# A change to a kernel

A Trainium2 kernel in Tile. Each change is traced through the code before it is run; then its result is given, and at the end why.

## The inputs

From the reference program:

~~~python
D_MODEL = 1024
BATCH = 1
SEQ = 512
DEPTH = 2
MEM_LEN = 256
D_FF = 2816
FFN_RES = 0.5
EPS = 1e-6
MIX_W = D_MODEL
CONV_W = D_MODEL // 4
CONV_LEN = 3
HG_HEAD_DIM = 64
HG_W = 3 * D_MODEL // 8
HG_HEADS = HG_W // HG_HEAD_DIM
HG_EXP_CLIP = 80.0
RW_HEAD_DIM = 64
RW_W = MIX_W - CONV_W - HG_W
RW_HEADS = RW_W // RW_HEAD_DIM
RW_DECAY_RANK = 64
RW_A_RANK = 64
RW_G_RANK = 128
RW_PROJ = 3 * RW_W + RW_DECAY_RANK + RW_A_RANK + RW_G_RANK
RW_SPLITS = (RW_W, 2 * RW_W, 3 * RW_W, 3 * RW_W + RW_DECAY_RANK, 3 * RW_W + RW_DECAY_RANK + RW_A_RANK)
RW_DECAY_SCALE = 0.606531
RW_GN_EPS = 64e-5
CONV_PROJ = 3 * CONV_W
HG_PROJ = 4 * HG_W
IN_W = CONV_PROJ + HG_PROJ + RW_PROJ
CHUNK = 64
XA_HEADS = 4
XA_HEAD_DIM = D_MODEL // XA_HEADS
kernel_name = 'hybrid_conv_hgrn2_rwkv7_macaron_memxattn'
_drawn_inputs = setup_inputs
def setup_inputs(seed: int = 0) -> dict:
    key = jax.random.key(seed)
    ks = iter(jax.random.split(key, 40))
    nrm = lambda shape, scale: jax.random.normal(next(ks), shape, jnp.float32) * scale
    gain = lambda shape: 1.0 + nrm(shape, 0.02)
    L, D = DEPTH, D_MODEL
    return {
        'x': nrm((BATCH, SEQ, D), 1.0),
        'mem': nrm((BATCH, MEM_LEN, D), 1.0),
        'ffn1_norm': gain((L, D)),
        'ffn1_w_in': nrm((L, D, 2 * D_FF), D ** -0.5),
        'ffn1_w_out': nrm((L, D_FF, D), D_FF ** -0.5),
        'mix_norm': gain((L, D)),
        'w_mix_in': nrm((L, D, IN_W), D ** -0.5),
        'w_mix_out': nrm((L, MIX_W, D), MIX_W ** -0.5),
        'conv_w': nrm((L, CONV_LEN, CONV_W), CONV_LEN ** -0.5),
        'conv_b': nrm((L, CONV_W), 0.02),
        'hgrn_lb_logits': nrm((L, HG_W), 0.1),
        'hgrn_norm': gain((L, HG_W)),
        'rwkv_mu': jax.random.uniform(next(ks), (L, RW_PROJ), jnp.float32),
        'rwkv_w0': nrm((L, RW_W), 0.5),
        'rwkv_w2': nrm((L, RW_DECAY_RANK, RW_W), RW_DECAY_RANK ** -0.5),
        'rwkv_a0': nrm((L, RW_W), 0.1),
        'rwkv_a2': nrm((L, RW_A_RANK, RW_W), RW_A_RANK ** -0.5),
        'rwkv_g2': nrm((L, RW_G_RANK, RW_W), RW_G_RANK ** -0.5),
        'rwkv_k_k': 0.85 + nrm((L, RW_W), 0.05),
        'rwkv_k_a': 1.0 + nrm((L, RW_W), 0.05),
        'rwkv_r_k': nrm((L, RW_HEADS, RW_HEAD_DIM), 0.1),
        'rwkv_ln_w': gain((L, RW_W)),
        'rwkv_ln_b': nrm((L, RW_W), 0.02),
        'xattn_norm': gain((L, D)),
        'mem_norm': gain((L, D)),
        'xattn_wq': nrm((L, D, D), D ** -0.5),
        'xattn_wkv': nrm((L, D, 2 * D), D ** -0.5),
        'xattn_wo': nrm((L, D, D), D ** -0.5),
        'ffn2_norm': gain((L, D)),
        'ffn2_w_in': nrm((L, D, 2 * D_FF), D ** -0.5),
        'ffn2_w_out': nrm((L, D_FF, D), D_FF ** -0.5),
        'final_norm': gain((D,)),
    }
def setup_inputs(seed=0):
    import zlib
    import numpy as np
    out = dict(_drawn_inputs(seed))
    spreads = {}
    factors = {'ffn1_norm': 3.542,
     'conv_b': 4.554,
     'hgrn_lb_logits': 8.0,
     'hgrn_norm': 6.198,
     'rwkv_a0': 2.974,
     'rwkv_k_k': 8.0,
     'rwkv_ln_w': 7.092,
     'rwkv_ln_b': 6.776,
     'xattn_norm': 8.0,
     'mem_norm': 8.0,
     'ffn2_norm': 5.441,
     'final_norm': 2.901}
    for name, (base, spread) in spreads.items():
        noise = np.random.default_rng([zlib.crc32(name.encode()), seed]).standard_normal(out[name].shape)
        drawn = base * np.exp(spread * noise) if base else spread * noise
        out[name] = jnp.asarray(drawn.astype(out[name].dtype))
    for name, factor in factors.items():
        out[name] = (out[name] * factor).astype(out[name].dtype)
    return out
~~~

## The kernel

This version passes the check below. Parts that the changes do not touch are left out, as marked.

~~~python
from collections import deque
from contextlib import ExitStack
import numpy as np
import concourse.bass as bass
import concourse.tile as tile
from concourse import mybir
from concourse._compat import with_exitstack
F32 = mybir.dt.float32
F32R = mybir.dt.float32r
I32 = mybir.dt.int32
AF = mybir.ActivationFunctionType
ALU = mybir.AluOpType
AX = mybir.AxisListType
PSUM = bass.MemoryType.PSUM
P = 128
T = 512
D = 1024
ND = D // P
# ... lines 19 to 23 left out
C = 64
H = C // 2
NC_ = T // C
# ... lines 27 to 48 left out
def shape_constants():
    s = np.arange(P)[:, None] % C
    t = np.arange(C)[None, :]
    ident = np.eye(P)
# ... lines 53 to 58 left out
    parts = [ident, ones, blk, smask] + lev + [scan]
    return np.ascontiguousarray(np.concatenate(parts, axis=1).astype(np.float32))
C_ID, C_ONE, C_BLK, C_SM = 0, 128, 256, 384
# ... lines 62 to 64 left out
class Slots:
# ... lines 66 to 80 left out
    def put(self, *ts):
        for t in ts:
            i, _ = self.held.pop(id(t))
            self.free.append(i)
# ... lines 85 to 90 left out
class Clock:
# ... lines 92 to 94 left out
        self.mode = None
# ... lines 96 to 106 left out
    def box(x):
# ... lines 108 to 112 left out
    def when(self, x, write=False, own=False):
        a, b, lo, hi = self.box(x)
# ... lines 115 to 126 left out
    def tile(self, pool, shape, dt, name, bufs):
        t = pool.tile(shape, dt, name=name, tag=name, bufs=bufs)
        names = self.names.setdefault(name, [])
        names.append(t.name)
# ... lines 131 to 133 left out
    def use(self, x, t, write):
        a, b, lo, hi = self.box(x)
        old = self.buf.get(self.key(x), [])
        if write:
            old = [r for r in old if not (a <= r[0] and r[1] <= b and lo <= r[2] and r[3] <= hi)]
            old.append((a, b, lo, hi, t, 0.0))
# ... lines 140 to 162 left out
    def note(self, engine, op, args, kw, ins=None):
# ... lines 164 to 166 left out
        if op == "copy_predicated":
            reads.append(aps[0])
# ... lines 169 to 174 left out
        elif op == "dma_start":
            size = aps[0].size() * 4
            first = t
            if engine in self.queue:
                self.queue[engine].append((t, len(self.queue[engine]), ins))
            t = self.fit("DMA", t + 2.0, size / 300e3)
        else:
# ... lines 182 to 185 left out
            if engine in self.queue:
                self.queue[engine].append((first, len(self.queue[engine]), ins))
        for x in outs:
            if self.key(x) in self.fresh:
                self.fresh.remove(self.key(x))
                self.buf[self.key(x)].append((0, INF, 0, INF, first, 0.0))
# ... lines 192 to 195 left out
    def matmul(self, op, ins, kw):
        w, x = ins[0], ins[1]
        rows = w.partition_size()
        cols = w.free_size() if op == "matmul" else rows
        mode = (rows, cols)
        n = x.free_size()
        t = 0.1 if mode != self.mode else 0.0
        self.mode = mode
        if op == "transpose":
            return t + 0.108
        if x.dtype == F32R:
            return t + n / 2400 + 0.0135
        if n > 64 * 4:
            return t + 1.68e-3 * n
        k = 1.67e-3 * max(cols, n) / 2
        return t + (k if rows <= 64 else 2 * k)
# ... lines 212 to 230 left out
        clock, engine, name = self.parts
# ... lines 232 to 237 left out
class Banks:
# ... lines 239 to 244 left out
    def get(self, dt=F32):
        t = self.clock.tile(self.pool, self.shape, dt, self.name, self.n)
        self.names.append(t.name)
        return t
ROOMS = (12, 14, 14)
def issue_in_order(tc, clock):
    dep = mybir.DependencyInfo(mybir.DependencyClass.NoSync, mybir.DependencyReason.DATA)
    for q in clock.queue.values():
        q = [x[2].ins for x in sorted(q, key=lambda x: x[:2])]
        for a, b in zip(q, q[1:]):
            tc.add_manual_dep(b, a.name, dep, reason="issue_in_order")
class Need:
    def __init__(self, *aps, keys=(), room=0, banks=(), ahead=0.0, spare=True):
        self.aps, self.keys, self.room, self.banks, self.ahead = aps, keys, room, banks, ahead
        self.spare = spare
@with_exitstack
def trunk(ctx: ExitStack, tc: tile.TileContext, a, out, parts=("ffn1", "mix", "xa", "ffn2"), dbg=None):
    nc = tc.nc
    clock = Clock()
    ve, se, gp = (Timed(clock, e, n) for e, n in ((nc.vector, "DVE"), (nc.scalar, "ACT"), (nc.gpsimd, "POOL")))
    sp = Timed(clock, nc.sync, "SP")
    class Pe:
        def matmul(self, *args, **kw):
            self.pin(nc.tensor.matmul(*args, **kw))
            clock.note("PE", "matmul", args, kw)
        def transpose(self, *args, **kw):
            self.pin(nc.tensor.transpose(*args, **kw))
            clock.note("PE", "transpose", args, kw)
        def pin(self, ins):
            tc.keep_in_program_order(ins)
    te = Pe()
# ... lines 276 to 282 left out
    psml = ctx.enter_context(tc.tile_pool(name="psml", bufs=3, space=PSUM))
# ... lines 284 to 286 left out
    smalls = Banks(clock, psml, [P, T], "pm", 3)
    serials = Banks(clock, pser, [P, T], "pt", 2)
    wst, whi, wlo = (Banks(clock, wpool, [P, 1024], n, k) for n, k in (("wst", 2), ("whi", 3), ("wlo", 3)))
    big, small, serial = bigs.get, smalls.get, serials.get
# ... lines 291 to 316 left out
    ident = cst[:, C_ID:C_ID + P]
# ... lines 318 to 361 left out
    def load_w(src, cols, piece=1024, between=None):
        st, hi, lo = wst.get(), whi.get(F32R), wlo.get(F32R)
        for o in range(0, cols, piece):
            cs = slice(o, min(cols, o + piece))
            sp.dma_start(st[:, cs], src[:, cs])
            if between:
                between(o // piece)
            se.activation(hi[:, cs], st[:, cs], AF.Copy)
            ve.tensor_tensor(lo[:, cs], st[:, cs], f32(hi[:, cs]), op=ALU.subtract)
        return hi, lo
    class Weights:
        def __init__(self):
            self.plan = deque()
        def add(self, src, cols=1024):
            self.plan.append([src, cols, None])
        def ahead(self, n):
            for e in list(self.plan)[:n]:
                if e[2] is None:
                    e[2] = load_w(*e[:2])
        def take(self, src, cols):
            have, c, w = self.plan[0]
            assert (have.name, have.offset, c) == (src.name, src.offset, cols)
# ... lines 384 to 389 left out
    def mm3(ps, w, wl, x, xl, start, stop):
        te.matmul(ps, w, x, start=start, stop=False)
        te.matmul(ps, w, xl, start=False, stop=False)
        te.matmul(ps, wl, x, start=False, stop=stop)
    def group_steps(ps, w, xs):
        n = len(xs)
        for k, (xh, xl) in enumerate(xs):
            mm3(ps, w[0][:, k * P:(k + 1) * P], w[1][:, k * P:(k + 1) * P], xh, xl, k == 0, k == n - 1)
            yield
    def group(ps, src, cols, xs):
        for _ in group_steps(ps, W.take(src, cols), xs):
            pass
        W.ahead(AHEAD)
    class Fill:
# ... lines 404 to 407 left out
        def add(self, key, src, cols, steps, post=None, after=None, room=2, xs=()):
            self.q.append((key, src, cols, steps, post, after, room, xs))
        def product(self, key, src, cols, xs, post, room=2):
            box = []
            def steps(w):
                box.append(big())
                return group_steps(box[0], w, xs)
            self.add(key, src, cols, steps, lambda: post(box[0]), room=room, xs=xs)
        def ready(self):
# ... lines 417 to 420 left out
            after, room, xs = self.q[0][5:]
            if (after and after not in self.done) or len(sl.free) < room:
                return None
            W.ahead(AHEAD)
            return max([bigs.free_at()] + [clock.when(x) for y in [W.plan[0][2]] + list(xs[:3]) for x in y])
        def step(self):
            if self.cur is None:
                key, src, cols, steps, post = self.q.popleft()[:5]
                self.cur = (key, iter(steps(W.take(src, cols)) or ()), post)
# ... lines 430 to 443 left out
        def run(self, *gens, calm=()):
            todo = [[g, Need(), False] for g in gens] + [[g, Need(), True] for g in calm]
            def ready(n, spare):
                if any(k not in self.done for k in n.keys) or len(sl.free) < n.room + (spare if n.room else 0):
                    return None
                return max([clock.when(x) - n.ahead for x in n.aps] + [b.free_at(k) for b, k in n.banks], default=0.0)
            while todo:
# ... lines 451 to 455 left out
                if i is None:
# ... lines 457 to 460 left out
                    if first == INF:
                        assert fill is not None, ([(n.keys, n.room) for _, n, _ in todo], len(sl.free), list(sl.held))
# ... lines 463 to 481 left out
    def rms_sums(acc, n):
        k = n // P
        ps = small()
        for i in range(k):
            te.matmul(ps[:, i:i + 1], acc[:, i * P:(i + 1) * P], ones[:, 0:1], start=True, stop=True)
# ... lines 487 to 494 left out
    def rms_spread(r, n, dst):
        ps = small()
        for i in range(n // P):
            for u in range(2):
                te.matmul(ps[:, i * P:(i + 1) * P], r[u][:, i:i + 1].to_broadcast([P, P]), identr,
                          start=u == 0, stop=u == 1)
        se.copy(dst, ps[:, :n])
    class Norm:
# ... lines 503 to 507 left out
        def chunk(self, d):
# ... lines 509 to 516 left out
            if self.name is not None:
                self.x.append(split(h[d], col(self.l, self.name, d)))
            elif self.l is None:
                y = sl.get()
                se.activation(y, h[d], AF.Copy, scale=vec[:, L * VL + d:L * VL + d + 1])
                self.scaled.append(y)
# ... lines 523 to 547 left out
    def start(name, src):
        n = Norm(0, name)
        def load(i):
            for d in (2 * i, 2 * i + 1):
                sp.dma_start(h[d], a["xT"][:, d, :])
                n.x.append(split(h[d], col(0, name, d)))
# ... lines 554 to 558 left out
    def ffn(l, which, n, nxt, between=None):
# ... lines 560 to 562 left out
        def gated(pg, pu):
# ... lines 564 to 568 left out
            act.append(split(u1))
            sl.put(g1, u1)
        for f0, f1 in SLABS:
            act = []
            for f in range(f0, f1):
                if f in between:
                    between[f]()
                pg = big()
# ... lines 577 to 579 left out
                pu = small() if first else big()
                group(pu, w_in[l, NF + f], 1024, n.x)
                if f == 0 and "w" in between:
                    first = pg, pu
                    sp.dma_start(cst, a["cst"])
                    ve.tensor_copy(identr, ident)
# ... lines 586 to 593 left out
            for d in range(ND):
                po = big()
# ... lines 596 to 603 left out
    def c8(x):
        return x.rearrange("p (c t) -> p c t", t=C)
# ... lines 606 to 608 left out
    def part(x, i, u):
        return x.rearrange("p (n u t) -> p n u t", u=2, t=LEVELS[i])[:, :, u, :]
    def corner(x, js, cs, a_, b_):
        q = C // 2
        return x[js.start + a_ * q:js.start + a_ * q + q, cs.start + b_ * q:cs.start + b_ * q + q]
    def corners(dst, src, a_, b_):
        q = C // 2
        for j in range(2):
            r = slice(j * C + a_ * q, j * C + a_ * q + q)
            d, s = (c8(x)[r, :, b_ * q:b_ * q + q] for x in (dst, src))
# ... lines 619 to 622 left out
    def merge(dst, i, src):
        w = C // (2 * LEVELS[i])
        hl = LEVELS[i]
        m = part(lev(i), i, 1).rearrange("p (o n) t -> p o n t", o=1).to_broadcast([P, NC_, w, hl])
        def v(x):
            return x.rearrange("p (c n u t) -> p c n u t", c=NC_, u=2, t=hl)[:, :, :, 1, :]
        ve.copy_predicated(v(dst), m.bitcast(I32), v(src))
    def turned(x, low, dst):
        high = 1 - low
        hs = slice(high * C, high * C + C)
        for hf in range(2):
            ps = small()
            for w in range(4):
                c = 4 * hf + w
                if c < NC_ - 1:
                    te.transpose(ps[:, w * P:(w + 1) * P], x[:, c * C:c * C + P], ident)
                else:
                    te.transpose(ps[0:C, w * P:(w + 1) * P], x[:, c * C:], ident)
                    te.matmul(ps[C:P, w * P + high * C:w * P + high * C + C], x[hs, 0:C], ident[hs, hs],
                              start=True, stop=True)
            pv = ps.rearrange("p (c j e) -> p c j e", j=2, e=C)
            se.copy(dst(low, 4 * hf, 4 * hf + 4), pv[0:C, :, low, :])
            nw = 3 + (hf == 0)
            se.copy(dst(high, 4 * hf + 1, 4 * hf + 1 + nw), pv[C:P, 0:nw, high, :])
            if hf:
                se.copy(dst(high, 0, 1), pv[C:P, 3:4, high, :])
    def evac(n, ps):
        t = sl.get()
        ve.tensor_tensor(t, ps, n.rstd, op=ALU.mult)
        return t
    def head_sum(src):
        ps = small()
        te.matmul(ps, blk, src, start=True, stop=True)
# ... lines 656 to 659 left out
        se.activation(x, t, AF.Copy, scale=omu[:, l * 11 + i:l * 11 + i + 1])
# ... lines 661 to 663 left out
    def rw_inputs(l, n, st, p):
        UV, Z, lr, X = st["UV"], st["Z"], st["lr"], st["X"]
        cs = slice(p * P, (p + 1) * P)
        yield Need(keys=[(l, f"k{p}"), (l, "wa")], room=ROOMS[p], spare=False)
        k, wa = X[f"k{p}"], X["wa"]
        yield Need(wa, banks=[(smalls, 2)])
        ps = small()
        te.matmul(ps, lr[0:C, 0, cs], wa[0:C, :], start=True, stop=True)
        lw = sl.get()
        se.activation(lw, ps, AF.Sigmoid, bias=col(l, "rwkv_w0", p))
        ps = small()
        te.matmul(ps, lr[C:P, 0, cs], wa[C:P, :], start=True, stop=True)
        ag = sl.get()
        se.activation(ag, ps, AF.Sigmoid, bias=col(l, "rwkv_a0", p))
# ... lines 678 to 682 left out
        kk = sl.get()
        se.activation(kk, k, AF.Copy, scale=col(l, "rwkv_k_k", p))
        t0 = sl.get()
        se.activation(t0, kk, AF.Square)
        ep = sl.get()
        se.activation(ep, G, AF.Exp, scale=-DECAY)
        se.activation(G, G, AF.Exp, scale=DECAY)
        se.activation(lw, lw, AF.Exp, scale=-DECAY)
        yield Need(t0, banks=[(smalls, 1)])
        ps = head_sum(t0)
        ve.tensor_scalar(t0, ps, 1e-24, None, ALU.max)
        se.activation(t0, t0, AF.Ln)
        se.activation(t0, t0, AF.Exp, scale=-0.5)
        ve.tensor_tensor(kk, kk, t0, op=ALU.mult)
        se.activation(t0, ag, AF.Identity, scale=col(l, "rwkv_k_a", p), bias=omka[:, l * 3 + p:l * 3 + p + 1])
        ve.tensor_tensor(k, t0, k, op=ALU.mult)
        ve.tensor_tensor(ag, kk, ag, op=ALU.mult)
        pc = clock.tile(tiny, [P, NC_], F32, f"pc{p}", 1)
        ve.tensor_copy(pc, c8(ep)[:, :, C - 1])
        st["pc"].append(pc)
        yield Need(keys=[(l, f"r{p}")], room=4, spare=False)
        r = X[f"r{p}"]
        AR, BK, BKH, BKT = [], [], [], []
        for hf in range(2):
# ... lines 707 to 709 left out
            ve.scalar_tensor_tensor(arv[:, :, 0, :], c8(kk[:, tt]), -1.0, c8(lw[:, tt]), op0=ALU.mult, op1=ALU.mult)
            ve.tensor_tensor(arv[:, :, 1, :], c8(r[:, tt]), c8(ep[:, tt]), op=ALU.mult)
            bk = sl.get()
            bkv = bk.rearrange("p (c u t) -> p c u t", u=2, t=C)
            e = c8(G[:, tt])
            for j in range(2):
                js = half(j)
                ve.tensor_tensor(bkv[js, :, j, :], c8(ag[:, tt])[js], e[js], op=ALU.mult)
                ve.tensor_tensor(bkv[js, :, 1 - j, :], c8(k[:, tt])[js], e[js], op=ALU.mult)
            AR.append(ar)
            BK.append(bk)
            if hf == 0:
                yield Need(room=2, spare=False)
        sl.put(lw, ag, kk, G)
        yield Need(keys=[(l, f"v{p}")])
        v = X[f"v{p}"]
        yield Need(v, banks=[(smalls, 2)])
        turned(v, 1, lambda j, c0, c1: UV[C - j * C:P - j * C, c0:c1, 2 * p + j, :])
        yield Need(room=5, spare=False)
        MSa, MSr = [sl.get() for _ in range(2)], [sl.get() for _ in range(2)]
        for hf in range(2):
            yield Need(BK[hf], AR[hf], banks=[(smalls, 2)])
            bk, ar = BK[hf], AR[hf]
            pj = [small(), small()]
            for c in range(4):
                for j in range(2):
                    js = half(j)
                    te.matmul(pj[j][:, cols(c, P)], bk[js, cols(c, P)], ar[js, cols(c, P)], start=True, stop=True)
            for j in range(2):
                ps4 = pj[j].rearrange("p (c u t) -> p c u t", u=2, t=C)
                ve.tensor_tensor(c8(MSa[j])[:, 4 * hf:4 * hf + 4], ps4[:, :, 0, :], mask_bc(smask[:, 0:C], 4),
                                 op=ALU.mult)
                ve.tensor_tensor(c8(MSr[hf])[:, 4 * j:4 * j + 4], ps4[:, :, 1, :], mask_bc(smask[:, C:P], 4),
# ... lines 743 to 745 left out
            ve.tensor_tensor(bkh.rearrange("p (c t) -> p c t", t=P), bk.rearrange("p (c t) -> p c t", t=P),
                             c8(ep[:, tt])[:, :, C - 1:C].to_broadcast([P, 4, P]), op=ALU.mult)
            sl.put(bk)
            BKH.append(bkh)
        for hf in range(2):
            bkh = BKH[hf]
            yield Need(bkh, banks=[(smalls, 1)])
            ps = small()
            for c in range(4):
                te.transpose(ps[:, cols(c, P)], bkh[:, cols(c, P)], ident)
# ... lines 756 to 758 left out
            BKT.append(bkt)
        st["AR"].append(AR)
        st["BKT"].append(BKT)
        st["MSr"].append(MSr)
        st["MSa"].append(MSa)
        for j in range(2):
            for b in range(2):
                o = ((p * 2 + j) * 2 + b) * NC_
                sp.dma_start(blocks_of(st["Ad"], o), c8(MSa[j])[rows32(j, b), :, b * H:(b + 1) * H])
        ve.scalar_tensor_tensor(t0, r, col(l, "rwkv_r_k", p), k, op0=ALU.mult, op1=ALU.mult)
        yield Need(*MSa, UV, t0, banks=[(smalls, 2)], room=1)
        ps = small()
        for c in range(NC_):
            for j in range(2):
                te.matmul(ps[half(j), cols(c)], MSa[j][half(1 - j), cols(c)], UV[half(1 - j), c, 2 * p + j, :],
                          start=True, stop=True)
        se.activation(Z[:, :, p, :], c8(ps), AF.Copy)
        ps = head_sum(t0)
        bon = sl.get()
        ve.tensor_tensor(bon, ps, v, op=ALU.mult)
# ... lines 779 to 781 left out
    def half(j):
        return slice(j * C, j * C + C)
    def cols(c, w=C):
        return slice(c * w, (c + 1) * w)
    def rows32(j, b):
        return slice(j * C + b * H, j * C + (b + 1) * H)
    def blocks_of(d, o):
        return d[o:o + NC_, :].rearrange("c (s t) -> s c t", t=H)
    def rw_solve(l, st):
        Ad, Td, MSa = st["Ad"], st["Td"], st["MSa"]
        n = 12 * NC_
        yield Need(keys=[(l, f"in{p}") for p in range(3)], room=4)
# ... lines 794 to 813 left out
        yield Need(room=6)
        tps = [sl.get() for _ in range(3)]
        for p in range(3):
            gp.memset(tps[p], 0.0)
            for j in range(2):
                for b in range(2):
                    sp.dma_start(c8(tps[p])[rows32(j, b), :, b * H:(b + 1) * H],
                                      blocks_of(Td, ((p * 2 + j) * 2 + b) * NC_))
        yield Need(*tps, room=5)
        tns = []
        for p in range(3):
            tns.append(sl.get())
            ve.transpose(tns[p], tps[p])
        yield Need(*tns, banks=[(serials, 2)], room=2)
# ... lines 828 to 830 left out
        ps = [serial(), serial()]
        for p in range(3):
            for c in range(NC_):
                for j in range(2):
                    te.matmul(place(ps, p, c)[rows32(j, 1), :], corner(MSa[p][j], half(j), cols(c), 0, 1),
                              corner(tns[p], half(j), cols(c), 0, 0), start=True, stop=True)
# ... lines 837 to 841 left out
        yield Need(*X, banks=[(serials, 2)])
        ps = [serial(), serial()]
        for p in range(3):
            for c in range(NC_):
                for j in range(2):
                    te.matmul(place(ps, p, c)[rows32(j, 0), :], place(X, p, c)[rows32(j, 1), :],
                              corner(tps[p], half(j), cols(c), 1, 1), start=True, stop=True)
        for p in range(3):
            for j in range(2):
                src = ps[p // 2][rows32(j, 0), p % 2 * 256:p % 2 * 256 + 256].rearrange("q (c t) -> q c t", t=H)
                dst = c8(tps[p])[rows32(j, 0), :, H:]
# ... lines 853 to 859 left out
        st["TT"].extend(tps)
    def rw_chain(l, st):
# ... lines 862 to 868 left out
        S = None
        for c in range(NC_):
            hf, cl = divmod(c, 4)
            yield Need(S if c else TT[0], *TT, Z[:, c], banks=[(serials, 1)], room=1)
            pa = serial()
            if c:
                for hd, p, j in heads:
                    te.matmul(pa[half(j), cols(p)], AR[p][hf][half(j), cl * P:cl * P + C], S[half(j), p, :],
                              start=p == 0, stop=True, skip_group_check=True)
                for hd, p, j in heads:
                    te.matmul(pa[half(j), right(p)], S[half(j), p, :], AR[p][hf][half(j), cl * P + C:(cl + 1) * P],
# ... lines 880 to 882 left out
                yield Need(R[:, :w3], banks=[(serials, 1)])
            pu = serial()
            for hd, p, j in heads:
                te.matmul(pu[half(j), cols(p)], TT[p][half(j), cols(c)],
                          R[half(j), cols(p)] if c else Z[half(j), 0, p, :], start=True, stop=True)
# ... lines 888 to 891 left out
            ve.tensor_copy(uvc[half(0), :, 0, :], pu3[half(0)])
            se.activation(uvc[half(1), :, 1, :], pu3[half(1)], AF.Copy)
            yield Need(UV[:, c])
            if c < NC_ - 1:
                for hd, p, j in heads:
                    te.matmul(pu[half(j), right(p)], BKT[p][hf][:, cl * P + j * C:cl * P + j * C + C],
                              UV[:, c, hd, :], start=True, stop=True)
                S2 = clock.tile(tiny, [P, 3, C], F32, "rwS", 3)
                if S is None:
                    ve.tensor_copy(S2, v3(pu[:, w3:2 * w3]))
                else:
                    for p in range(3):
                        ve.scalar_tensor_tensor(S2[:, p, :], S[:, p, :], st["pc"][p][:, c:c + 1],
                                                pu[:, right(p)], op0=ALU.mult, op1=ALU.add)
            for hd, p, j in heads:
                te.matmul(pa[half(j), right(p)], UV[:, c, hd, :], MSr[p][hf][:, cols(4 * j + cl)],
                          start=c == 0 and p == 0, stop=True, skip_group_check=True)
            se.activation(Z[:, c], v3(pa[:, w3:2 * w3]), AF.Copy)
            if c < NC_ - 1:
                S = S2
# ... lines 912 to 915 left out
    def rw_post(l, st, ys):
        Z = st["Z"]
        yt = []
        yield Need(keys=[(l, "gd")], room=10)
        bon = [fetch(f"bon{p}") for p in range(3)]
        gd = fetch("gd")
        for p in range(3):
            yield Need(Z, banks=[(smalls, 1)])
            y = sl.get()
            ps = head_sum(Z[:, :, p, :])
            ve.scalar_tensor_tensor(c8(y), c8(ps), -1.0 / C, Z[:, :, p, :], op0=ALU.mult, op1=ALU.add)
            t = sl.get()
            se.activation(t, y, AF.Square)
            yt.append((y, t))
        for y, t in yt:
            yield Need(t, banks=[(smalls, 1)])
# ... lines 932 to 939 left out
        for p in range(3):
            y, t = yt[p]
            yield Need(y, gd, banks=[(smalls, 1)], room=2)
            ps = small()
            te.matmul(ps, st["lr"][:, 1, p * P:(p + 1) * P], gd, start=True, stop=True)
            ve.tensor_tensor(y, ps, y, op=ALU.mult)
            ys.append(split(y))
            sl.put(y, t, bon[p])
        sl.put(gd)
    def hg_gates(l, st, p):
        q, f, v, g = (fetch(f"{w}{p}") if p else st["X"][f"{w}{p}"] for w in ("hq", "hf", "hv", "hgate"))
        lb = lbt[:, l, p:p + 1]
        x, m, e1, e2 = sl.get(), sl.get(), sl.get(), sl.get()
        yield Need(f)
        ve.tensor_scalar(x, f, -1.0, 80.0, ALU.mult, ALU.min)
        ve.tensor_scalar(m, x, 0.5, 0.0, ALU.mult, ALU.max)
        se.activation(e2, f, AF.Abs)
        se.activation(e2, e2, AF.Exp, scale=-1.0)
        se.activation(e1, m, AF.Exp, scale=-1.0)
        yield Need()
        ve.tensor_tensor(x, x, m, op=ALU.subtract)
        se.activation(x, x, AF.Exp)
        ve.scalar_tensor_tensor(x, x, lb, e1, op0=ALU.mult, op1=ALU.add)
        se.activation(e2, e2, AF.Ln, bias=1.0)
        se.activation(x, x, AF.Ln)
        yield Need(x)
        ve.scalar_tensor_tensor(e1, f, 0.0, e2, op0=ALU.min, op1=ALU.subtract)
        ve.tensor_tensor(m, m, x, op=ALU.add)
        ve.tensor_tensor(m, m, e1, op=ALU.add)
        k = sl.get()
        ve.tensor_tensor(k, e1, f, op=ALU.subtract)
        se.activation(k, k, AF.Exp)
        se.activation(k, k, AF.Copy, scale=oml[:, l, p:p + 1])
        yield Need(m, room=1)
        b = sl.get()
        ve.tensor_tensor_scan(b, scanm, m, 0.0, op0=ALU.mult, op1=ALU.add)
        sl.put(x, m, e1, e2, f)
        b3 = c8(b)
        yield Need(b)
        kh = sl.get()
        ve.tensor_tensor(c8(kh), b3[:, :, C - 1:C].to_broadcast([P, NC_, C]), b3, op=ALU.subtract)
        se.activation(kh, kh, AF.Exp)
        ve.tensor_tensor(kh, k, kh, op=ALU.mult)
        dec = clock.tile(tiny, [P, NC_], F32, "dec", 4)
        se.activation(dec, b3[:, :, C - 1], AF.Exp)
        return q, k, v, g, b, kh, dec
    def hg_pair(l, st, p, ys):
        yield Need(keys=[(l, f"hg{p}")], room=11 if p else 7)
        q, k, v, g, b, kh, dec = yield from hg_gates(l, st, p)
        def tok(x):
            y = sl.get()
            turned(x, 0, lambda j, c0, c1: c8(y)[j * C:j * C + C, c0:c1, :])
            return y
        yield Need(v, banks=[(smalls, 2)], room=4)
        vT = tok(v)
        sl.put(v)
        def each():
            for c in range(NC_):
                for j in range(2):
                    yield c, half(j), cols(c)
        att = sl.get()
        att3 = c8(att)
        def scores(ks, qs, i):
            ps = small()
            for c, js, cs in each():
                if i == 6:
                    te.matmul(ps[js, cs], ks[js, cs], qs[js, cs], start=True, stop=True)
                elif i == 0:
                    te.matmul(corner(ps, js, cs, 0, 1), ks[js, cs][:, 0:C // 2], qs[js, cs][:, C // 2:],
                              start=True, stop=True)
                else:
                    te.matmul(part(ps[js, cs], i, 1), ks[js, cs], part(qs[js, cs], i, 1), start=True, stop=True)
            if i == 0:
                corners(att, ps, 0, 1)
            elif i == 6:
                ve.tensor_tensor(att3, c8(ps), mask_bc(lev(6), NC_), op=ALU.mult)
            else:
                merge(att, i, ps)
        def scaled(hl):
            def blocks(x):
                return x.rearrange("p (n u t) -> p n u t", u=2, t=hl)
            w = sl.get()
            bb, wb = blocks(b), blocks(w)
            ref = bb[:, :, 0, hl - 1:hl].to_broadcast([P, T // (2 * hl), hl])
            ve.tensor_tensor(wb[:, :, 0, :], ref, bb[:, :, 0, :], op=ALU.subtract)
            ve.tensor_tensor(wb[:, :, 1, :], bb[:, :, 1, :], ref, op=ALU.subtract)
            se.activation(w, w, AF.Exp)
            ve.tensor_tensor(wb[:, :, 0, :], blocks(k)[:, :, 0, :], wb[:, :, 0, :], op=ALU.mult)
            ve.tensor_tensor(wb[:, :, 1, :], blocks(q)[:, :, 1, :], wb[:, :, 1, :], op=ALU.mult)
            return w
        w = scaled(LEVELS[0])
        yield Need(k, q, banks=[(smalls, 1)])
        scores(k, q, 6)
        yield Need(kh, banks=[(smalls, 2)], room=2)
        khT = tok(kh)
        sl.put(kh)
        for i, hl in enumerate(LEVELS):
            w2 = scaled(LEVELS[i + 1]) if i + 1 < len(LEVELS) else None
            yield Need(w, banks=[(smalls, 1)], room=1)
            scores(w, w, i)
            sl.put(w)
            w = w2
            if i == 1:
                yield Need(khT, vT, banks=[(smalls, 1)], room=1)
                ps = small()
                for c, js, cs in each():
                    if c < NC_ - 1:
                        te.matmul(ps[js, cs], khT[js, cs], vT[js, cs], start=True, stop=True)
                sl.put(khT)
                S = sl.get()
                ve.tensor_copy(S[:, C:2 * C], ps[:, 0:C])
                for c in range(1, NC_ - 1):
                    ve.scalar_tensor_tensor(S[:, cols(c + 1)], S[:, cols(c)], dec[:, c:c + 1], ps[:, cols(c)],
                                            op0=ALU.mult, op1=ALU.add)
            if i == 4:
                sl.put(k)
                qh = sl.get()
                se.activation(qh, b, AF.Exp)
                ve.tensor_tensor(qh, q, qh, op=ALU.mult)
                sl.put(q, b)
        yield Need(att, S, qh, banks=[(smalls, 1)])
        ps = small()
        for c, js, cs in each():
            te.matmul(ps[js, cs], vT[js, cs], att[js, cs], start=True, stop=c == 0)
            if c:
                te.matmul(ps[js, cs], S[js, cs], qh[js, cs], start=False, stop=True)
        sl.put(vT, att, S, qh)
        o_ = sl.get()
        se.activation(o_, ps, AF.Copy)
        t = sl.get()
        se.activation(t, o_, AF.Square)
        yield Need(t, banks=[(smalls, 1)], room=2)
        ps = head_sum(t)
        se.activation(t, ps, AF.Ln, scale=1.0 / C, bias=eps_c)
        se.activation(t, t, AF.Exp, scale=-0.5)
        ve.tensor_tensor(o_, o_, g, op=ALU.mult)
        ve.tensor_tensor(o_, o_, t, op=ALU.mult)
        ys[p] = split(o_)
        sl.put(o_, t, g)
    def conv_in(l, n, i, X, ps):
        z = X[f"cz{i}"]
        ve.tensor_tensor(z, z, n.rstd, op=ALU.mult)
        ve.tensor_tensor(z, ps, z, op=ALU.mult)
        t = X[f"ct{i}"] = sl.get()
        ve.tensor_scalar(t, z, col(l, "conv_w", 4 + i), col(l, "conv_b", i), ALU.mult, ALU.add)
        ve.scalar_tensor_tensor(t[:, 1:], z[:, :T - 1], col(l, "conv_w", 2 + i), t[:, 1:], op0=ALU.mult, op1=ALU.add)
        ve.scalar_tensor_tensor(t[:, 2:], z[:, :T - 2], col(l, "conv_w", i), t[:, 2:], op0=ALU.mult, op1=ALU.add)
        ve.tensor_tensor(t, t, n.rstd, op=ALU.mult)
        sl.put(z)
    def conv_out(l, n, i, X, ps, ys):
        t = X[f"ct{i}"]
        ve.tensor_tensor(t, ps, t, op=ALU.mult)
        ys.append(split(t))
        sl.put(t)
    def mix(l, n, nxt):
        park()
        lr = clock.tile(cpool, [P, 2, 384], F32, "lr", 1)
        se.dma_start(lr, a["lowrank"][l])
        UV = clock.tile(cpool, [P, NC_, 6, C], F32, "UV", 1)
        Z = clock.tile(cpool, [P, NC_, 3, C], F32, "Z", 1)
        X = {}
        st = dict(AR=[], BKT=[], UV=UV, Z=Z, MSr=[], MSa=[], TT=[], pc=[], lr=lr, X=X)
        for w in ("Ad", "Td"):
            st[w] = clock.tile(dram, [12 * NC_, H * H], F32, w, 1)
        ya, yc, yb = [], [], [None] * 3
        def add(key, j, post):
            F.product((l, key), a["w_mix_in"][l, j], 1024, n.x, lambda ps: n.after(lambda: post(ps)))
        def add_rw(key, i, fn=None):
            def post(ps):
                X[key] = rw_shift(l, n, i, ps)
                if fn:
                    fn(X[key])
# ... lines 1112 to 1119 left out
            add(key, j, post)
        def add_hg(p):
            def gate(g):
                se.activation(g, g, AF.Silu)
                se.activation(g, g, AF.Copy, scale=col(l, "hgrn_norm", p))
                F.done.add((l, f"hg{p}"))
            add_plain(f"hf{p}", HG0 + 3 + p)
            add_plain(f"hv{p}", HG0 + 6 + p)
            add_plain(f"hq{p}", HG0 + p, lambda q: se.activation(q, q, AF.Silu))
            add_plain(f"hgate{p}", HG0 + 9 + p, gate)
        def add_conv(i, after=None):
            add_plain(f"cz{i}", 2 + i)
            add(f"cx{i}", 4 + i, lambda ps: conv_in(l, n, i, X, ps))
            add(f"cb{i}", i, lambda ps: (conv_out(l, n, i, X, ps, yc), after and after()))
        add_rw("wa", 9, lambda wa: se.activation(wa[0:C, :], wa[0:C, :], AF.Tanh))
        for p in range(3):
            add_rw(f"k{p}", 3 + p)
            add_rw(f"r{p}", p)
            add_rw(f"v{p}", 6 + p)
            if p == 2:
                add_hg(0)
        add_hg(1)
        add_hg(2)
        def gd_done(gd):
            se.activation(gd, gd, AF.Sigmoid)
            send("gd", gd)
        add_rw("gd", 10, gd_done)
        add_conv(0)
        add_conv(1, n.release)
        kv, mem_normed = mem_kv(l)
        def seq(*gens):
            for g in gens:
                yield from g
        def out(d, c0, c1, ys, last=False):
            def post(ps):
                ve.tensor_tensor(h[d], ps, h[d], op=ALU.add)
                if last:
                    nxt.chunk(d)
            F.product((l, f"o{c0}{d}"), a["w_mix_out"][l, d, :, c0 * P:c1 * P], (c1 - c0) * P, ys, post)
        def hgrn(p):
            yield from hg_pair(l, st, p, yb)
            if all(yb):
                for d in range(ND):
                    yield Need(room=3)
                    unpark(d)
                    out(d, 5, 8, yb)
        F.run(seq(rw_solve(l, st), rw_chain(l, st), rw_post(l, st, ya)), mem_normed(),
              calm=[rw_inputs(l, n, st, p) for p in range(3)] + [hgrn(p) for p in range(3)])
        ya += yc
        for d in range(ND):
            out(d, 0, 5, ya, True)
        F.finish()
        for x in ya + yb:
            sl.put(*x)
        return nxt, kv
    rmem = cpool.tile([P, MEM], F32, name="rmem", tag="rmem")
    def load_mem(i):
        m = sl.get()
        sp.dma_start(m, a["memT"][:, i * T:(i + 1) * T])
        return m
    mem = {}
    def mem_sums():
        acc = sl.get()
        for i in range(4):
            m = load_mem(i)
            se.activation(m if i else acc, m, AF.Square)
            if i:
                ve.tensor_tensor(acc, acc, m, op=ALU.add)
            sl.put(m)
        ve.tensor_tensor(acc[:, :MEM], acc[:, :MEM], acc[:, MEM:], op=ALU.add)
        mem["acc"] = acc
    def mem_rms():
        mem["r"] = rms_sums(mem["acc"], MEM)
        sl.put(mem["acc"])
    def mem_spread():
        rms_spread(mem["r"], MEM, rmem)
    def mem_kv(l):
        mn, mx = [], []
        def normed():
            yield Need(keys=[(l, "hv2")], room=12)
            for i in range(4):
                yield Need(room=6)
                m = load_mem(i)
                yield Need(m, room=5)
                for u in range(2):
                    x = m[:, u * MEM:(u + 1) * MEM]
                    ve.scalar_tensor_tensor(x, x, col(l, "mem_norm", 2 * i + u), rmem, op0=ALU.mult, op1=ALU.mult)
                mn.append(split(m))
                mx.extend(tuple(z[:, u * MEM:(u + 1) * MEM] for z in mn[i]) for u in range(2))
                sl.put(m)
            F.done.add((l, "xm"))
        kT, vv = [None] * XH, []
        def key_steps(hd, u, box):
            def steps(w):
                if not box:
                    box.append(big())
                return group_steps(box[0][:, u * MEM:(u + 1) * MEM], w, mx)
            return steps
        def value_steps(kp, box):
            def steps(w):
                if kp == 0:
                    box.extend((big(), big()))
                for kk in range(2):
                    kc = 2 * kp + kk
                    xh, xl = mx[kc]
                    for m in range(2):
                        mc = slice(m * P, (m + 1) * P)
                        wh, wl = w[0][:, kk * T:(kk + 1) * T], w[1][:, kk * T:(kk + 1) * T]
                        mm3(box[m], xh[:, mc], xl[:, mc], wh, wl, kc == 0, kc == ND - 1)
                        yield
            return steps
        def key_done(hd, box):
            kT[hd] = split(box[0])
        def value_done(box, free):
            vv.append([split(b) for b in box])
            if free:
                for x in mn:
                    sl.put(*x)
        def add_keys(hd, box):
            for u in range(2):
                F.add((l, f"xk{hd}"), a["xattn_wk"][l, 2 * hd + u], 1024, key_steps(hd, u, box),
                      u == 1 and (lambda: key_done(hd, box)), (l, "xm"), xs=mx)
        def add_values(e, box):
            for kp in range(4):
                F.add((l, f"xv{e}"), a["xattn_wv"][l, e, kp], 1024, value_steps(kp, box),
                      kp == 3 and (lambda: value_done(box, e == 1)))
        for hd in range(XH):
            add_keys(hd, [])
        for e in range(2):
            add_values(e, [])
        return (kT, vv), normed
    def xattn(l, n, nxt, kv):
        kT, vv = kv
        qs, os_ = [None] * ND, [None] * ND
        def add_q(j):
            def post(ps):
                qf = sl.get()
                ve.tensor_tensor(qf, ps, n.rstd, op=ALU.mult)
                qs[j] = split(qf)
                sl.put(qf)
                if j == ND - 1:
                    n.release()
            F.product((l, f"xq{j}"), a["xattn_wq"][l, j], 1024, n.x, lambda ps: n.after(lambda: post(ps)))
        def add_o(d, h0):
            def post(ps):
                ve.tensor_tensor(h[d], ps, h[d], op=ALU.add)
                if h0:
                    nxt.chunk(d)
            k = slice(4 * h0, 4 * h0 + 4)
            F.product((l, f"xo{h0}{d}"), a["xattn_wo"][l, d, :, 4 * h0 * P:4 * (h0 + 1) * P], 4 * P, os_[k], post)
        def head(hd):
            yield Need(keys=[(l, f"xq{2 * hd + 1}")])
            kh, kl = kT[hd]
            prs = []
            for tp in range(2):
                yield Need(*qs[2 * hd], *qs[2 * hd + 1], banks=[(smalls, 1)], room=1)
                ps = small()
                for ti in range(2):
                    tcs = slice((2 * tp + ti) * P, (2 * tp + ti + 1) * P)
                    for u in range(2):
                        qh, ql = qs[2 * hd + u]
                        us = slice(u * MEM, (u + 1) * MEM)
                        mm3(ps[:, ti * MEM:(ti + 1) * MEM], qh[:, tcs], ql[:, tcs], kh[:, us], kl[:, us],
# ... lines 1283 to 1295 left out
                prs.append(pr)
            sl.put(*kT[hd], *qs[2 * hd], *qs[2 * hd + 1])
            pT = []
            for m in range(2):
                yield Need(*prs, banks=[(serials, 1)], room=2)
                ps = serial()
                for t in range(4):
                    o = t % 2 * MEM + m * P
                    te.transpose(ps[:, t * P:(t + 1) * P], prs[t // 2][:, o:o + P], ident)
                pT.append(split(ps))
            sl.put(*prs)
            for u in range(2):
                e, eo = divmod(hd * MEM + u * P, T)
                yield Need(*pT[0], *pT[1], banks=[(bigs, 1)], room=2)
                ps = big()
                for m in range(2):
                    vh, vl = vv[e][m]
                    mm3(ps, vh[:, eo:eo + P], vl[:, eo:eo + P], pT[m][0], pT[m][1], m == 0, m == 1)
                os_[2 * hd + u] = split(ps)
            for x in pT:
                sl.put(*x)
        def heads(hd):
            yield from head(hd)
            ended.append(hd)
            if len(ended) > 1 and {0, 1} <= set(ended) and not queued:
                queued.append(1)
                for d in range(ND):
                    add_o(d, 0)
        ended, queued = [], []
        for j in range(ND):
            add_q(j)
        F.run(*[heads(hd) for hd in range(XH)])
        for x in vv[0] + vv[1]:
            sl.put(*x)
        for d in range(ND):
            add_o(d, 1)
        F.finish()
        for x in os_:
            sl.put(*x)
        return nxt
    def plan_ffn(l, which):
        w_in, w_out = a[f"ffn{which}_w_in"], a[f"ffn{which}_w_out"]
        for f0, f1 in SLABS:
            for f in range(f0, f1):
                W.add(w_in[l, f])
                W.add(w_in[l, NF + f])
            for d in range(ND):
                W.add(w_out[l, d, :, f0 * P:f1 * P], (f1 - f0) * P)
    def plan_mix(l):
        rw, hg = ([[b + i + p for i in o] for p in range(3)] for b, o in ((RW0, (3, 0, 6)), (HG0, (3, 6, 0, 9))))
        order = [RW0 + 9] + rw[0] + rw[1] + rw[2] + hg[0] + hg[1] + hg[2] + [RW0 + 10]
        for j in order + [i + j for i in range(2) for j in (2, 4, 0)]:
            W.add(a["w_mix_in"][l, j])
        for j in range(2 * XH):
            W.add(a["xattn_wk"][l, j])
        for e in range(2):
            for kp in range(4):
                W.add(a["xattn_wv"][l, e, kp])
        for c0, c1 in ((5, 8), (0, 5)):
            for d in range(ND):
                W.add(a["w_mix_out"][l, d, :, c0 * P:c1 * P], (c1 - c0) * P)
    def plan_xa(l):
        for d in range(ND):
            W.add(a["xattn_wq"][l, d])
        for h0 in range(2):
            for d in range(ND):
                W.add(a["xattn_wo"][l, d, :, 4 * h0 * P:4 * (h0 + 1) * P], 4 * P)
    steps = [(l, s) for l in range(L) for s in ("ffn1", "mix", "xa", "ffn2") if s in parts]
    norms = {"ffn1": "ffn1_norm", "mix": "mix_norm", "xa": "xattn_norm", "ffn2": "ffn2_norm"}
    plans = {"ffn1": lambda l: plan_ffn(l, 1), "mix": plan_mix, "xa": plan_xa, "ffn2": lambda l: plan_ffn(l, 2)}
    for l, s in steps:
        plans[s](l)
    n = start("ffn1_norm", a["ffn1_w_in"][0, 0])
    for i, (l, s) in enumerate(steps):
        nxt = Norm(steps[i + 1][0], norms[steps[i + 1][1]]) if i + 1 < len(steps) else Norm(None, None)
        if s == "ffn1":
            n = ffn(l, 1, n, nxt, {"w": True, 9: mem_sums, 11: mem_rms, 12: mem_spread} if l == 0 else {})
        elif s == "mix":
            n, kv = mix(l, n, nxt)
        elif s == "xa":
            n = xattn(l, n, nxt, kv)
        else:
            n = ffn(l, 2, n, nxt)
        for d in range(ND):
            dump(f"h_{l}_{s}_{d}", h[d])
    for d in range(ND):
        ve.tensor_tensor(n.scaled[d], n.scaled[d], n.rstd, op=ALU.mult)
        (sp if d % 2 else se).dma_start(out[:, d, :], n.scaled[d])
    issue_in_order(tc, clock)
    if dbg is not None and "low" in dbg:
        print("free slots at the least:", sl.low)
def _ktile(w, cols):
    l, k, n = w.shape
    return np.ascontiguousarray(
        w.reshape(l, k // P, P, n // cols, cols).transpose(0, 3, 2, 1, 4).reshape(l, n // cols, P, k // P * cols))
def _cols(v):
    return v.reshape(-1, P).T
def lay_out(i):
    i = {k: np.asarray(v) for k, v in i.items()}
    r = {}
    r["xT"] = np.ascontiguousarray(i["x"][0].T.reshape(ND, P, T).transpose(1, 0, 2))
    r["memT"] = np.ascontiguousarray(i["mem"][0].T.reshape(ND, P, MEM).transpose(1, 0, 2).reshape(P, ND * MEM))
    for w in (1, 2):
        r[f"ffn{w}_w_in"] = _ktile(i[f"ffn{w}_w_in"], P)
# ... lines 1400 to 1410 left out
    cols = []
    for l in range(L):
        for name, c in VCOLS:
            cols.append(_cols(i[name][l].reshape(c * P)))
    cols.append(_cols(i["final_norm"]))
    r["vec"] = np.ascontiguousarray(np.concatenate(cols, axis=1))
# ... lines 1417 to 1433 left out
~~~

## The check

Each version is built for the chip and then run in the instruction-level simulator with its race detector on. The run must end, and the outputs must be finite and agree with the reference within bounds. A version can fail by a data race, a semaphore race, a deadlock, NaN or inf, wrong values, a read of memory that it has not written, or a refusal by the build. The simulator fills memory that was never written with NaN and refuses most reads of bytes that still belong to an earlier tile. Tile gives a tile its slot at its first write; tiles of one tag take their slots in the order in which the code first writes them, while other ready work may be reordered; a deadlock over slots is found when the kernel is built.

## Change 1, to the kernel above

~~~diff
--- before.py
+++ after.py
@@ -988,27 +988,31 @@
         q, k, v, g, b, kh, dec = yield from hg_gates(l, st, p)
         def tok(x):
             y = sl.get()
-            turned(x, 0, lambda j, c0, c1: c8(y)[j * C:j * C + C, c0:c1, :])
+            ps = small()
+            for w in range(4):
+                te.transpose(ps[:, cols(w, P)], x[:, cols(w, P)], ident)
+            se.copy(y, ps)
             return y
-        yield Need(v, banks=[(smalls, 2)], room=4)
+        yield Need(v, banks=[(smalls, 1)], room=4)
         vT = tok(v)
         sl.put(v)
         def each():
-            for c in range(NC_):
-                for j in range(2):
-                    yield c, half(j), cols(c)
+            for u in range(2):
+                for w in range(NC_ // 2):
+                    for v in range(2):
+                        j = v ^ u
+                        yield 2 * w + v, (half(j), cols(2 * w + v)), (half(v), cols(2 * w + j))
         att = sl.get()
         att3 = c8(att)
         def scores(ks, qs, i):
             ps = small()
-            for c, js, cs in each():
+            for c, f, t in each():
                 if i == 6:
-                    te.matmul(ps[js, cs], ks[js, cs], qs[js, cs], start=True, stop=True)
+                    te.matmul(ps[t], ks[f], qs[f], start=True, stop=True)
                 elif i == 0:
-                    te.matmul(corner(ps, js, cs, 0, 1), ks[js, cs][:, 0:C // 2], qs[js, cs][:, C // 2:],
-                              start=True, stop=True)
+                    te.matmul(corner(ps, *t, 0, 1), ks[f][:, 0:C // 2], qs[f][:, C // 2:], start=True, stop=True)
                 else:
-                    te.matmul(part(ps[js, cs], i, 1), ks[js, cs], part(qs[js, cs], i, 1), start=True, stop=True)
+                    te.matmul(part(ps[t], i, 1), ks[f], part(qs[f], i, 1), start=True, stop=True)
             if i == 0:
                 corners(att, ps, 0, 1)
             elif i == 6:
@@ -1030,7 +1034,7 @@
         w = scaled(LEVELS[0])
         yield Need(k, q, banks=[(smalls, 1)])
         scores(k, q, 6)
-        yield Need(kh, banks=[(smalls, 2)], room=2)
+        yield Need(kh, banks=[(smalls, 1)], room=2)
         khT = tok(kh)
         sl.put(kh)
         for i, hl in enumerate(LEVELS):
@@ -1042,9 +1046,9 @@
             if i == 1:
                 yield Need(khT, vT, banks=[(smalls, 1)], room=1)
                 ps = small()
-                for c, js, cs in each():
+                for c, f, t in each():
                     if c < NC_ - 1:
-                        te.matmul(ps[js, cs], khT[js, cs], vT[js, cs], start=True, stop=True)
+                        te.matmul(ps[f], khT[t], vT[t], start=True, stop=True)
                 sl.put(khT)
                 S = sl.get()
                 ve.tensor_copy(S[:, C:2 * C], ps[:, 0:C])
@@ -1059,10 +1063,13 @@
                 sl.put(q, b)
         yield Need(att, S, qh, banks=[(smalls, 1)])
         ps = small()
-        for c, js, cs in each():
-            te.matmul(ps[js, cs], vT[js, cs], att[js, cs], start=True, stop=c == 0)
-            if c:
-                te.matmul(ps[js, cs], S[js, cs], qh[js, cs], start=False, stop=True)
+        blocks = list(each())
+        for two in zip(blocks[::2], blocks[1::2]):
+            for c, f, t in two:
+                te.matmul(ps[f], vT[t], att[t], start=True, stop=c == 0)
+            for c, f, t in two:
+                if c:
+                    te.matmul(ps[f], S[f], qh[f], start=False, stop=True)
         sl.put(vT, att, S, qh)
         o_ = sl.get()
         se.activation(o_, ps, AF.Copy)
~~~

### Trace

**Step 1, the hunks in order.**
- `tok`: two `small()` banks through `turned` become one bank with four 128x128 transposes and one `se.copy`. The new token layout puts chunk parity on the partition half.
- `Need(v, ...)` and `Need(kh, ...)`: smalls 2 become 1.
- `each()`: yields `c`, `f` (channel layout) and `t` (token layout), with `u` outermost.
- `scores`: writes `ps[t]` in one "pm" bank, reads `ks[f]`, `qs[f]`.
- State product at `i == 1`: writes `ps[f]`, reads `khT[t]`, `vT[t]`.
- Output product: pairs of blocks; first `vT[t]`, `att[t]`, then `S[f]`, `qh[f]`, both into `ps[f]`.
- No semaphore, DRAM tensor, tag or tile size changes.

**Step 2, does the token layout agree with `t`?** For `w`, `te.transpose(ps[:, cols(w, P)], x[:, cols(w, P)], ident)` turns tokens 128w..128w+127. Chunk 2w+v lands on partitions `half(v)`; channel 64j+e lands in column 128w+64j+e, which is `cols(2 * w + j)`.
- First trip (u=0, w=0, v=0): j=0, c=0, `f`=(0:64, 0:64), `t` the same.
- Middle trip (u=1, w=0, v=0): j=1, c=0, `f`=(64:128, 0:64), `t`=(0:64, 64:128). Head 1 of chunk 0 is there.
- Last trip (u=1, w=3, v=1): j=0, c=7, `f`=(0:64, 448:512), `t`=(64:128, 384:448). Correct.

The 16 trips cover every chunk and head once. All 512 columns of `ps` are written before `se.copy(y, ps)`, so nothing unwritten is copied.

**Step 3, names.** `v` and `w` inside `each` and `w` inside `tok` are locals of nested functions, so the outer `v` and `w = scaled(...)` are untouched. `f` and `t` become locals of the body; `t = sl.get()` comes after the last loop over `t`. `corner(ps, *t, 0, 1)` receives two slices with a `start`. These hold.

**Step 4, values of scores and masks.** `ps[t]` holds K-transposed times Q for one chunk and head. `mask_bc(lev(6), NC_)`, `merge` and `corners` treat both halves and all eight column blocks alike; the constants use `s = np.arange(P) % C`, the same for both halves. A permutation of blocks is harmless. Level 6 writes all of `att` before the partial merges. The merges read only the `part(..., 1)` columns, which the matmuls write.

**Step 5, state and output values.** `te.matmul(ps[f], khT[t], vT[t])` contracts the 64 tokens on `half(v)` and writes head j at `half(j)`, `cols(c)`. For c=7 nothing is written; the recurrence reads `cols(1)`..`cols(6)` and the copy reads `cols(0)`. Both operands of each matmul start on the same partition: `vT[t]`/`att[t]` at 64v, `S[f]`/`qh[f]` at 64j. `S` column block 0 is never read, since `if c:` guards it.

**Step 6, accumulation bits.** In the output loop the first pair is c=0 at `half(0)` and c=1 at `half(1)`. The Trainium skill's PSUM page says a first matmul clears bits over the bank times the quadrants it writes. The two starts touch quadrants 0-1 and 2-3, so neither clears the other, and c=1's second matmul then finds its bits set. The next pair opens only after both accumulations are issued. For u=1 the pair is (c=0, `half(1)`), (c=1, `half(0)`), again separate. In issue order the bits are right.

**Step 7, slots and banks.** `tok` holds one bank and releases it after the copy, within the lowered `banks=[(smalls, 1)]`. `sl.get()` comes as before under room 4 and 2. No new cycle appears over the three "pm" slots.

**Step 8, which row tiles write which quadrants?** The moving operand's start partition picks the row tile and the output's start picks the column tile. The old code used `js` for all three, so quadrants 0-1 were only ever written from rows 0-63, and quadrants 2-3 from rows 64-127. In the new `scores`, operands sit at 64j and output at 64v:
- u=0: (row 0 to partition 0), (row 64 to partition 64), repeated four times.
- u=1: (row 64 to partition 0), (row 0 to partition 64), repeated four times.

At the turn the order is A: c=6, row 0 to partitions 0-63; B: c=7, row 64 to 64-127; C: c=0, head 1, row 64 to 0-63. A and C come from different row tiles and enter the same bank and quadrants, with only B between. B shares its rows with C but nothing with A, so it does not hold C behind A.

**Step 9, is A ordered before C?** The matmuls are pinned by `tc.keep_in_program_order(ins)`, which gives issue order. The PSUM page reports that matmuls start and complete in order, yet that different row tiles may not access one bank at the same time, that software must synchronise them, and that two such writes into one bank and quadrant raise the collision error. In-order completion does not prevent overlap: the tensor engine page gives starts about 4 ns apart for different row tiles. No semaphore or other engine's access stands between A and C, and both belong to one `ps`, for which queue order alone remains. The suspicion stays open as a fault.

**Step 10, the output product.** In u=1, w=0 the order is: row 0 to `half(1)` (`vT[t]`, c=0), row 64 to `half(0)` (c=1), then c=0 skips its `S` term, then row 0 to `half(0)` (`S[f]`, c=1). The second and third are adjacent, from different row tiles, and hit the very same addresses: the third accumulates onto the second. From w=1 on: row 0 to `half(1)`, row 64 to `half(0)`, row 64 to `half(1)`, row 0 to `half(0)`; again each accumulation comes from the other row tile than its start. Pairing by `two` spaces them by one matmul but adds no wait. The state product has the turn of step 8 too.

**Step 11, other places.** Transposes use all 128 rows and have their own bank. `se.copy(y, ps)` depends on the tile as usual. Neither adds a hazard.

**Step 12, weighing.** Layout, masks, bits, names and slots all hold, so finite wrong values or NaN in program order are unlikely. What remains is one kind of fault: different row tiles writing one bank and quadrant of a single `ps` with only queue order, first met at the turn of `each()` in `scores(k, q, 6)` and sharpest in the output accumulation. The forecast is that the race detector reports this as a PSUM conflict. A pass would need the simulator to take queue order on the tensor engine as enough, which leaves real doubt.

Verdict before the run: it fails with a data race (chance of passing: 36 in 100).

### Result

The version failed with a data race.

~~~text
PsumBankConflict: PSUM bank conflict (core 0): PE WRITE(pm_3734) and the earlier PE WRITE(pm_3734) both use PSUM bank 4, partitions 0-31, and nothing orders them: the earlier instruction is PE instruction #2192 and engine PE is only synchronized with PE instructions through #2174. PSUM collision: two Tensor Engine matmuls from different row tiles (stationary operands at SBUF partitions 0 and 64, tiling mode 64x64) write the same PSUM bank quadrant (partitions 0-63 and 0-63) without ordering. The PE array runs different row tiles of one tiling mode concurrently; on trn2 this is NRT error 1004 (PSUM_COLLISION) at 4 or more fp32 columns per matmul and silently wrong sums at 1-2 columns.
Prior Instruction I-3741 :  PE Matmult out=[dt.float32@pm_3734_set+384:[[512, 64], [1, 64]]] in=[dt.float32@s50_222_3457_set+384:[[512, 64], [1, 64]], dt.float32@s9_236_3628_set+384:[[512, 64], [1, 64]]] start_tensor_calc=True stop_tensor_calc=True tile_size=(64, 64) tile_position=(0, 0) 
Current Instruction I-3743 :  PE Matmult out=[dt.float32@pm_3734_set+64:[[512, 64], [1, 64]]] in=[dt.float32@s50_222_3457_set+32768:[[512, 64], [1, 64]], dt.float32@s9_236_3628_set+32768:[[512, 64], [1, 64]]] start_tensor_calc=True stop_tensor_calc=True tile_size=(64, 64) tile_position=(64, 0) 
~~~

## Trying a fix

Steps 8 and 9 found it: `pm_3734` is the `ps` of `scores(k, q, 6)`, I-3741 and I-3743 are A and C, and bank 4 is written from row tiles 0 and 64. Per quadrant, each row tile needs its own bank, in step 10's products too.

~~~diff
--- before.py
+++ after.py
@@ -624,7 +624,7 @@
         w = C // (2 * LEVELS[i])
         hl = LEVELS[i]
-        m = part(lev(i), i, 1).rearrange("p (o n) t -> p o n t", o=1).to_broadcast([P, NC_, w, hl])
+        m = part(lev(i), i, 1).rearrange("p (o n) t -> p o n t", o=1).to_broadcast([P, NC_ // 2, w, hl])
         def v(x):
-            return x.rearrange("p (c n u t) -> p c n u t", c=NC_, u=2, t=hl)[:, :, :, 1, :]
+            return x.rearrange("p (c n u t) -> p c n u t", c=NC_ // 2, u=2, t=hl)[:, :, :, 1, :]
         ve.copy_predicated(v(dst), m.bitcast(I32), v(src))
     def turned(x, low, dst):
@@ -1002,22 +1002,24 @@
                     for v in range(2):
                         j = v ^ u
-                        yield 2 * w + v, (half(j), cols(2 * w + v)), (half(v), cols(2 * w + j))
+                        yield 2 * w + v, j, (half(j), cols(2 * w + v)), (half(v), cols(2 * w + j))
         att = sl.get()
-        att3 = c8(att)
         def scores(ks, qs, i):
-            ps = small()
-            for c, f, t in each():
+            pj = [small(), small()]
+            for c, j, f, t in each():
+                o = t[0], cols(c // 2)
                 if i == 6:
-                    te.matmul(ps[t], ks[f], qs[f], start=True, stop=True)
+                    te.matmul(pj[j][o], ks[f], qs[f], start=True, stop=True)
                 elif i == 0:
-                    te.matmul(corner(ps, *t, 0, 1), ks[f][:, 0:C // 2], qs[f][:, C // 2:], start=True, stop=True)
+                    te.matmul(corner(pj[j], *o, 0, 1), ks[f][:, 0:C // 2], qs[f][:, C // 2:], start=True, stop=True)
                 else:
-                    te.matmul(part(ps[t], i, 1), ks[f], part(qs[f], i, 1), start=True, stop=True)
-            if i == 0:
-                corners(att, ps, 0, 1)
-            elif i == 6:
-                ve.tensor_tensor(att3, c8(ps), mask_bc(lev(6), NC_), op=ALU.mult)
-            else:
-                merge(att, i, ps)
+                    te.matmul(part(pj[j][o], i, 1), ks[f], part(qs[f], i, 1), start=True, stop=True)
+            for j in range(2):
+                dst, src = att[:, cols(j, T // 2)], pj[j][:, 0:T // 2]
+                if i == 0:
+                    corners(dst, src, 0, 1)
+                elif i == 6:
+                    ve.tensor_tensor(c8(dst), c8(src), mask_bc(lev(6), NC_ // 2), op=ALU.mult)
+                else:
+                    merge(dst, i, src)
         def scaled(hl):
             def blocks(x):
@@ -1033,5 +1035,5 @@
             return w
         w = scaled(LEVELS[0])
-        yield Need(k, q, banks=[(smalls, 1)])
+        yield Need(k, q, banks=[(smalls, 2)])
         scores(k, q, 6)
         yield Need(kh, banks=[(smalls, 1)], room=2)
@@ -1040,19 +1042,19 @@
         for i, hl in enumerate(LEVELS):
             w2 = scaled(LEVELS[i + 1]) if i + 1 < len(LEVELS) else None
-            yield Need(w, banks=[(smalls, 1)], room=1)
+            yield Need(w, banks=[(smalls, 2)], room=1)
             scores(w, w, i)
             sl.put(w)
             w = w2
             if i == 1:
-                yield Need(khT, vT, banks=[(smalls, 1)], room=1)
-                ps = small()
-                for c, f, t in each():
+                yield Need(khT, vT, banks=[(smalls, 2)], room=1)
+                pv = [small(), small()]
+                for c, j, f, t in each():
                     if c < NC_ - 1:
-                        te.matmul(ps[f], khT[t], vT[t], start=True, stop=True)
+                        te.matmul(pv[c % 2][f], khT[t], vT[t], start=True, stop=True)
                 sl.put(khT)
                 S = sl.get()
-                ve.tensor_copy(S[:, C:2 * C], ps[:, 0:C])
+                ve.tensor_copy(S[:, C:2 * C], pv[0][:, 0:C])
                 for c in range(1, NC_ - 1):
-                    ve.scalar_tensor_tensor(S[:, cols(c + 1)], S[:, cols(c)], dec[:, c:c + 1], ps[:, cols(c)],
+                    ve.scalar_tensor_tensor(S[:, cols(c + 1)], S[:, cols(c)], dec[:, c:c + 1], pv[c % 2][:, cols(c)],
                                             op0=ALU.mult, op1=ALU.add)
             if i == 4:
@@ -1062,16 +1064,20 @@
                 ve.tensor_tensor(qh, q, qh, op=ALU.mult)
                 sl.put(q, b)
-        yield Need(att, S, qh, banks=[(smalls, 1)])
-        ps = small()
-        blocks = list(each())
-        for two in zip(blocks[::2], blocks[1::2]):
-            for c, f, t in two:
-                te.matmul(ps[f], vT[t], att[t], start=True, stop=c == 0)
-            for c, f, t in two:
-                if c:
-                    te.matmul(ps[f], S[f], qh[f], start=False, stop=True)
+        yield Need(att, S, qh, banks=[(smalls, 2)])
+        ps, po = small(), small()
+        for c, j, f, t in each():
+            own = c % 2 == j
+            te.matmul((ps if own else po)[f], vT[t], att[t[0], cols(NC_ // 2 * j + c // 2)],
+                      start=True, stop=c == 0 or not own)
+            if c:
+                te.matmul(ps[f], S[f], qh[f], start=not own, stop=True)
         sl.put(vT, att, S, qh)
         o_ = sl.get()
-        se.activation(o_, ps, AF.Copy)
+        se.activation(o_[:, C:], ps[:, C:], AF.Copy)
+        se.activation(o_[half(0), 0:C], ps[half(0), 0:C], AF.Copy)
+        se.activation(o_[half(1), 0:C], po[half(1), 0:C], AF.Copy)
+        o4, p4 = (x.rearrange("p (w u t) -> p w u t", u=2, t=C) for x in (o_, po))
+        ve.tensor_tensor(o4[half(0), :, 1, :], p4[half(0), :, 1, :], o4[half(0), :, 1, :], op=ALU.add)
+        ve.tensor_tensor(o4[half(1), 1:, 0, :], p4[half(1), 1:, 0, :], o4[half(1), 1:, 0, :], op=ALU.add)
         t = sl.get()
         se.activation(t, o_, AF.Square)
~~~

Scores now split banks by head, states by chunk parity, and outputs by whether the token half equals the head half, so each quadrant of a bank sees one row tile. Each product takes two of three `pm` banks, evacuated before the next yield. Risks are the head-major `att` columns, the unwritten block of `ps` at chunk 0, which is skipped, the left-out lines of `corners`, and slot order. Recounting these favours a pass. Chance of passing: 83 in 100.

The patched version passed the check.

The patched version was not run on a chip. The patch cures the fault by giving each row tile its own bank per quadrant, and keeps the one-bank transposes. It costs one more `pm` bank in each score, state and output product, and it drops the pairing by `two` and the single evacuation of the scores and of the output. The two-bank state and output products were not tested alone. That `corners` takes half-width views rested on left-out lines.

## Why change 1 failed

The deciding rule is in the Trainium skill's PSUM page: different row tiles may not access one bank and quadrant at the same time, and software must order them. Disjoint columns do not help. Before the change, `js` chose both operands and output, so one row tile wrote each half of a bank. A chip is exposed too: where such writes overlap, the skill measures error 1004 at 4 or more columns, and these have 64.

The trace in hindsight. Steps 8 and 9 decided it: step 8 found two blocks written into one bank half from different row tiles, and step 9 found no wait between them.

The result settles the doubt of step 12: queue order on the tensor engine is not taken as enough between row tiles. Step 10's pairs, in the output and state products, follow from the same rule, but the failing run stopped at the first conflict and did not show them.

Step 4's view of masks and `corners` leaned partly on left-out lines.

To carry over. When a change alters the partitions on which matmul operands or outputs start, list for each PSUM bank and quadrant which row tiles write it. Wherever two row tiles of one tiling mode write the same bank and quadrant, look for a wait between them or give them different banks for that quadrant; issue order and disjoint columns do not replace that.
